# A change to a kernel

A Trainium2 kernel in raw Bass. Each change is traced through the code before it is run; then its result is given, and at the end why.

## The inputs

From the reference program:

~~~python
D_MODEL = 1024
BATCH = 1
SEQ = 128
DEPTH = 2
DEC_BATCH = 1
DEC_SEQ = 512
PAST_LEN = 128
GRID_W = 64
EPS = 1e-6
ROPE_BASE = 10000.0
Q_BLOCK = 128
N_BRANCH = 4
BRANCH_W = D_MODEL // 4
NA_HEADS = 4
NA_HEAD_DIM = 64
NA_KH = 8
NA_KW = 16
MLA_HEADS = 4
MLA_NOPE = 64
MLA_ROPE = 32
MLA_V = 64
MLA_Q_RANK = 384
MLA_KV_RANK = 256
DF_HEADS = 4
DF_HD = 32
DF_V = 64
SSM_HEADS = 4
SSM_P = 64
SSM_GROUPS = 2
SSM_N = 64
SSM_CONV = 3
SSM_CHUNK = 128
SSM_CONV_DIM = SSM_HEADS * SSM_P + 2 * SSM_GROUPS * SSM_N
N_EXPERTS = 16
EXPERT_FF = 1024
CAP_FACTOR = 2
IN_WIDTHS = (NA_HEADS * NA_HEAD_DIM, NA_HEADS * NA_HEAD_DIM, NA_HEADS * NA_HEAD_DIM,
             MLA_Q_RANK, MLA_KV_RANK, MLA_ROPE,
             DF_HEADS * 2 * DF_HD, DF_HEADS * 2 * DF_HD, DF_HEADS * DF_V,
             SSM_HEADS * SSM_P, SSM_HEADS * SSM_P, SSM_GROUPS * SSM_N, SSM_GROUPS * SSM_N, 2 * SSM_HEADS,
             N_BRANCH * D_MODEL)
IN_WIDTH = sum(IN_WIDTHS)
~~~

The reference program's inputs, by name, type and shape:

~~~text
x_prompt: float32 [1, 128, 1024]
x_sample: float32 [1, 512, 1024]
cache_na_k: float32 [1, 2, 128, 4, 64]
cache_na_v: float32 [1, 2, 128, 4, 64]
cache_mla_ckv: float32 [1, 2, 128, 256]
cache_mla_krope: float32 [1, 2, 128, 32]
cache_df_k: float32 [1, 2, 128, 4, 2, 32]
cache_df_v: float32 [1, 2, 128, 4, 64]
state_ssm: float32 [1, 2, 2, 4, 64, 64]
c: float32 [1, 1024]
c_ctx: float32 [1024]
mod_w: float32 [2, 1024, 6144]
mod_b: float32 [2, 6144]
norm1_g: float32 [2, 1024]
norm2_g: float32 [2, 1024]
w_in: float32 [2, 1024, 7080]
na_rel_bias: float32 [2, 4, 15, 31]
mla_q_norm_g: float32 [2, 384]
mla_kv_norm_g: float32 [2, 256]
mla_w_uq: float32 [2, 384, 384]
mla_w_ukv: float32 [2, 256, 512]
df_lambda: float32 [2, 4, 32]
df_subln_g: float32 [2, 64]
ssm_conv_w: float32 [2, 3, 512]
ssm_conv_b: float32 [2, 512]
ssm_dt_bias: float32 [2, 2, 4]
ssm_a_log: float32 [2, 2, 4]
ssm_d: float32 [2, 4]
ssm_norm_g: float32 [2, 256]
w_branch: float32 [2, 4, 256, 1024]
w_out: float32 [2, 1024, 1024]
router_w: float32 [2, 1024, 16]
exp_w_gate: float32 [2, 16, 1024, 1024]
exp_w_up: float32 [2, 16, 1024, 1024]
exp_w_down: float32 [2, 16, 1024, 1024]
final_norm_g: float32 [1024]
~~~

## The kernel

This version passes the check below. Parts that the changes do not touch are left out, as marked.

~~~python
import math
from contextlib import ExitStack, contextmanager
import numpy as np
import concourse.bass as bass
from concourse import mybir
F32 = mybir.dt.float32
F32R = mybir.dt.float32r
ALU = mybir.AluOpType
ACT = mybir.ActivationFunctionType
AXX = mybir.AxisListType.X
P = 128
D = 1024
KD = D // P
SAMPLE, PROMPT, CTX = 512, 128, 128
T = SAMPLE + PROMPT
NT = T // P
# ... lines 17 to 19 left out
GRID_W = 64
# ... lines 21 to 26 left out
SLOTS = CAP_S + CAP_P
# ... lines 28 to 35 left out
class Count:
    def __init__(self, sem):
        self.sem, self.n = sem, 0
# ... lines 39 to 42 left out
    def link(self, eng, ins):
        self.mark(ins)
        eng.wait_ge(self.sem, self.n)
class Load:
    def __init__(self, sem):
        self.sem, self.n = sem, 0
# ... lines 49 to 58 left out
        def sem(name):
            s = own.enter_context(nc.semaphore(name))
            sems.append(s.num)
            return s
        def sb(name, shape, dt=F32):
            return own.enter_context(nc.sbuf_tensor(name, shape, dt))
# ... lines 65 to 75 left out
C_ID, C_LE, C_GE, C_ROT, C_BLK, C_ONE, C_SLOT, C_WIN = 0, 128, 256, 384, 512, 640, 768, 768 + SLOTS
C_COS = C_WIN + GRID_W
C_SIN = C_COS + SAMPLE
C_TOK = C_SIN + SAMPLE
C_PAIR = C_TOK + NT
C_END = C_PAIR + 2
# ... lines 82 to 94 left out
def build(nc, io):
    with ExitStack() as whole:
        def sb(name, shape, dt=F32):
            return whole.enter_context(nc.sbuf_tensor(name, shape, dt))
        g = {}
        g["ps"] = whole.enter_context(nc.psum_tensor("ps", [P, 8, 512], F32))
        g["cst"] = sb("cst", [P, C_END])
# ... lines 102 to 113 left out
        with nc.sbuf_tensor("mod_raw", MOD_RAW, F32) as place:
# ... lines 115 to 118 left out
        with nc.Fori(0, DEPTH) as layer:
# ... lines 120 to 125 left out
                tensor(heads, "sz", [P, 2, T])
                tensor(heads, "dtr", [P, NT, 8])
                with ExitStack() as attn:
                    tensor(attn, "kt", [P, K_N, KEYS])
                    tensor(attn, "qt", [P, 4, T])
                    tensor(attn, "v", [P, 6, 512])
                    tensor(attn, "cq", [P, 3, T])
                    projections(nc, io, g, layer)
                    in_weights.close()
                    tensor(branches, "br", [P, 4, 2, T], side="right")
                    for name, shape in (("qn", [P, 2, T]), ("qr", [P, T]), ("kn", [P, 2, KEYS]), ("mv", [P, 6, 256]),
                                        ("bias", [P, HEADS, 16, GRID_W])):
                        tensor(attn, name, shape)
                    latent_heads(nc, io, g, layer)
                    attention(nc, io, g, layer)
                tensor(branches, "merge_raw", MERGE_RAW, side="right")
                ssm(nc, io, g, layer)
                heads.close()
                merge(nc, io, g, layer)
            norm(nc, g, "n2", g["gs2"], g["mod"][:, 24:32, :])
            with ExitStack() as moe:
                tensor(moe, "expert_raw", EXPERT_RAW)
                tensor(moe, "rows", [SLOTS, NE], mybir.dt.uint32)
                tensor(moe, "weight", [SLOTS, NE])
                with ExitStack() as route:
                    for name, shape in (("htok", [P, NT, D]), ("pos", [P, NT, NE]), ("aff", [P, NT, NE])):
                        tensor(route, name, shape)
                    router(nc, io, g, layer)
                    choose(nc, io, g)
                experts(nc, io, g, layer)
            add_experts(nc, io, g, layer)
        with nc.sbuf_tensor("mod_raw_last", MOD_RAW, F32):
            finish(nc, io, g)
MOD_RAW = [P, 4, KD, 512]
IN_RAW, MERGE_RAW, EXPERT_RAW = [P, 2, KD, 2 * P + 4], [P, 2, KD + 2, 2 * P], [P, 4, KD, 512]
FEATURE_UNITS = FEATURE_CHUNKS // 2
def load_mod(sp, io, g, layer, n):
    src = io["mod_w"][bass.ds(layer, 1)] if not isinstance(layer, int) else io["mod_w"][layer:layer + 1]
    sp.dma_start(g["mod_raw"][:, n % 4], src.rearrange("l (k p) n -> p (l k) n", p=P)[:, :, n * 512:(n + 1) * 512]).then_inc(
        g["mod_raw_loaded"][n % 4], 16)
def in_unit(i):
    return (i * 2 * P, 2 * P) if i < FEATURE_UNITS else (M_V + (i - FEATURE_UNITS) * IN_RAW[3], IN_RAW[3])
def load_in(sp, io, g, layer, i):
    c, n = in_unit(i)
    sp.dma_start(g["in_raw"][:, i % 2, :, 0:n], layer_row(io["w_mix"], layer).rearrange("(k p) n -> p k n", p=P)[:, :, c:c + n]).then_inc(
        g["in_raw_loaded"][i % 2], 16)
GATE_UNITS, OUT_UNITS = 4 * KD // 2, KD // 2
def merge_loads(i):
    return 32 if i < GATE_UNITS else 16
def load_merge(sp, io, g, layer, i):
    raw, loaded, W = g["merge_raw"][:, i % 2], g["merge_raw_loaded"][i % 2], MERGE_RAW[3]
    if i < GATE_UNITS:
        w_gate = layer_row(io["w_in"], layer)[:, O_GATE:IN_W].rearrange("(k p) n -> p k n", p=P)
        n, c = divmod(i * W, D)
        sp.dma_start(raw[:, 0:KD], w_gate[:, :, i * W:(i + 1) * W]).then_inc(loaded, 16)
        w_branch = layer_row(io["w_branch"], layer).rearrange("n (k p) d -> n p k d", p=P)
        sp.dma_start(raw[:, KD:KD + 2], w_branch[n][:, :, c:c + W]).then_inc(loaded, 16)
    else:
        c = (i - GATE_UNITS) * W
        sp.dma_start(raw[:, 0:KD], layer_row(io["w_out"], layer).rearrange("(k p) n -> p k n", p=P)[:, :, c:c + W]).then_inc(loaded, 16)
EXPERT_UNITS = 6
def load_expert(sp, io, g, layer, e, matrix, half, slot):
    src = io[("exp_w_gate", "exp_w_up", "exp_w_down")[matrix]][bass.ds(layer, 1)]
    src = src[:, e:e + 1] if isinstance(e, int) else src[:, bass.ds(e, 1)]
    columns = slice(half * 512, (half + 1) * 512)
    sp.dma_start(g["expert_raw"][:, slot], src.rearrange("l e (k p) n -> p (l e k) n", p=P)[:, :, columns]).then_inc(
        g["expert_raw_loaded"][slot], 16)
def begin(nc, io, g):
    with stage(nc) as (block, sem, sb):
        sb("mod_raw_begin", MOD_RAW)
        start_loads = Load(sem("start_loads"))
        @block.sync
        def _(sp):
            start_loads.start(sp, g["cst"][:], io["cst"])
            start_loads.start(sp, g["x"][:], io["x"])
            start_loads.start(sp, g["cond"][:], io["cond"])
            start_loads.start(sp, g["fin"][:], io["fin"])
            for n in range(MOD_RAW[1]):
                load_mod(sp, io, g, 0, n)
            sp.wait_ge(start_loads.sem, start_loads.total)
# ... lines 206 to 280 stand in the diff
                                         vec[:, V_MODB:V_MODB + 48].unsqueeze(2).broadcast_to([P, 48, 2]), ALU.add))
            for gs, first, gain in ((g["gs1"], 8, V_N1), (g["gs2"], 32, V_N2)):
                silu.mark(v.scalar_tensor_tensor(
                    out=gs[:], in0=mod[:, first:first + 8, :], scalar=1.0,
                    in1=vec[:, gain:gain + 8].unsqueeze(2).broadcast_to([P, KD, 2]), op0=ALU.add, op1=ALU.mult))
def norm(nc, g, name, gain, shift, fetch=None, store=None):
    ps, x, h, cst = g["ps"], g["x"], g["h"], g["cst"]
    with stage(nc) as (block, sem, sb):
        sq = sb(name + "_sq", [P, 4, T])
        ms = sb(name + "_ms", [P, T])
        root = sb(name + "_root", [P, T])
        rstd = sb(name + "_rstd", [P, T])
        xn = sb(name + "_xn", [P, 4, T])
        sq_ready, sq_used, ms_ready, root_ready, rstd_ready, xn_ready, h_ready = (
            sem(name + s) for s in ("_sq_ready", "_sq_used", "_ms_ready", "_root_ready", "_rstd_ready", "_xn_ready", "_h_ready"))
        h_prompt_ready, stored = sem(name + "_h_prompt_ready"), sem(name + "_stored")
        @block.sync
        def _(sp):
            if fetch:
                fetch(sp)
            if store is not None:
                for k in range(KD):
                    sp.wait_ge(h_ready, k + 1)
                    sp.dma_start(store[:, k], h[:, k]).then_inc(stored, 16)
                sp.wait_ge(stored, 16 * KD)
        @block.scalar
        def _(act):
            for k in range(KD):
                if k >= 4:
                    act.wait_ge(sq_used, k - 3)
                act.activation(sq[:, k % 4], x[:, k], ACT.Square).then_inc(sq_ready, 1)
            act.wait_ge(ms_ready, 1)
            act.activation(root[:], ms[:], ACT.Sqrt).then_inc(root_ready, 1)
            if shift is not None:
                for k in range(KD):
                    act.wait_ge(xn_ready, k + 1)
                    act.activation(h[:, k, 0:SAMPLE], xn[:, k % 4, 0:SAMPLE], ACT.Identity,
                                   bias=shift[:, k, 0:1], scale=gain[:, k, 0:1]).then_inc(h_ready, 1)
        @block.gpsimd
        def _(pool):
            if shift is not None:
                for k in range(KD):
                    pool.wait_ge(xn_ready, k + 1)
                    pool.tensor_scalar(h[:, k, SAMPLE:T], xn[:, k % 4, SAMPLE:T], gain[:, k, 1:2], shift[:, k, 1:2],
                                       ALU.mult, ALU.add).then_inc(h_prompt_ready, 1)
        @block.tensor
        def _(pe):
            for k in range(KD):
                pe.wait_ge(sq_ready, k + 1)
                pe.matmul(ps[:, 0, :], cst[:, C_ONE:C_ONE + P], sq[:, k % 4, 0:SAMPLE], start=(k == 0), stop=(k == KD - 1))
                pe.matmul(ps[:, 1, 0:PROMPT], cst[:, C_ONE:C_ONE + P], sq[:, k % 4, SAMPLE:T],
                          start=(k == 0), stop=(k == KD - 1)).then_inc(sq_used, 1)
        @block.vector
        def _(v):
            v.wait_ge(sq_used, KD)
            v.tensor_scalar(ms[:], ps[:, 0:2].rearrange("p a b -> p (a b)")[:, 0:T], 1.0 / D, EPS, ALU.mult, ALU.add).then_inc(ms_ready, 1)
            v.wait_ge(root_ready, 1)
            v.reciprocal(rstd[:], root[:]).then_inc(rstd_ready, 1)
            v.wait_ge(rstd_ready, 1)
            for k in range(KD):
                if shift is None:
                    v.scalar_tensor_tensor(out=h[:, k], in0=x[:, k], scalar=gain[:, k:k + 1], in1=rstd[:],
                                           op0=ALU.mult, op1=ALU.mult).then_inc(h_ready, 1)
                else:
                    if k >= 4:
                        v.wait_ge(h_ready, k - 3)
                        v.wait_ge(h_prompt_ready, k - 3)
                    v.tensor_tensor(xn[:, k % 4], x[:, k], rstd[:], ALU.mult).then_inc(xn_ready, 1)
def projections(nc, io, g, layer):
    ps, h = g["ps"], g["h"]
    kt, qt, v_sb, sx, sz = g["kt"], g["qt"], g["v"], g["sx"], g["sz"]
    raw, raw_loaded = g["in_raw"], g["in_raw_loaded"]
    RAW, SPLIT, WV = 2, 2, IN_RAW[3]
    NU = FEATURE_UNITS + 2
    HALF = T // 2
    HALVES = ((0, HALF, 0), (HALF, T, 1))
    def key(c):
        return [(kt[:, c, 0:HALF], 0, HALF, 0), (kt[:, c, HALF:SAMPLE], HALF, SAMPLE, 1), (kt[:, c, OWN_P:KEYS], SAMPLE, T, 1)]
    def conv(c):
        return [(sx[:, c, SX_S:SX_S + HALF], 0, HALF, 0), (sx[:, c, SX_S + HALF:SX_S + SAMPLE], HALF, SAMPLE, 1),
# ... lines 361 to 369 left out
    with stage(nc) as (block, sem, sb):
        whi = sb("in_w_hi", [P, SPLIT, KD, WV], F32R)
        wlo = sb("in_w_lo", [P, SPLIT, KD, WV], F32R)
        h_hi = sb("in_h_hi", [P, KD, T], F32R)
        h_lo = sb("in_h_lo", [P, KD, T], F32R)
        h_hi_ready, h_lo_ready, w_hi_ready, w_lo_ready, ctx_loaded, chunk_done, copied_v, copied_a, pads = (
# ... lines 376 to 379 left out
        def _(sp):
            ctx.start(sp, kt[:, :, SAMPLE:OWN_P], layer_row(io["ctx_k"], layer))
            ctx.start(sp, v_sb[:, 4, :], layer_row(io["ctx_v"], layer))
            for i in range(RAW, NU):
                sp.wait_ge(w_lo_ready, i - RAW + 1)
# ... lines 385 to 387 left out
        def _(pe):
# ... lines 389 to 391 left out
            for i in range(FEATURE_CHUNKS):
                s, b = (i // 2) % SPLIT, 2 * (i % 4)
                cols = slice((i % 2) * P, (i % 2 + 1) * P)
                if i % 2 == 0:
                    pe.wait_ge(w_lo_ready, i // 2 + 1)
                free_pair(i)
                for k in range(KD):
                    if i == 0:
                        pe.wait_ge(h_lo_ready, k + 1)
                    for a, z, o in HALVES:
                        dst = ps[:, b + o, 0:HALF]
                        pe.matmul(dst, whi[:, s, k, cols], h_hi[:, k, a:z], start=(k == 0), stop=False)
                        pe.matmul(dst, whi[:, s, k, cols], h_lo[:, k, a:z], start=False, stop=False)
                        last = pe.matmul(dst, wlo[:, s, k, cols], h_hi[:, k, a:z], start=False, stop=(k == KD - 1))
                last.then_inc(chunk_done, 1)
            pe.wait_ge(w_lo_ready, NU)
            for t in range(NT):
# ... lines 409 to 412 left out
                for k in range(KD):
                    for o in range(2):
                        s, dst = (FEATURE_UNITS + o) % SPLIT, ps[:, b + o, 0:WV]
                        pe.matmul(dst, h_hi[:, k, toks], whi[:, s, k, :], start=(k == 0), stop=False)
                        pe.matmul(dst, h_hi[:, k, toks], wlo[:, s, k, :], start=False, stop=False)
                        last = pe.matmul(dst, h_lo[:, k, toks], whi[:, s, k, :], start=False, stop=(k == KD - 1))
# ... lines 419 to 440 left out
        def _(v):
            def split_lo(i):
                v.wait_ge(w_hi_ready, i + 1)
                n = width(i)
                v.tensor_tensor(wlo[:, i % SPLIT, :, 0:n], raw[:, i % RAW, :, 0:n],
                                whi[:, i % SPLIT, :, 0:n].bitcast(F32), ALU.subtract).then_inc(w_lo_ready, 1)
            split_lo(0)
            for k in range(KD):
                v.wait_ge(h_hi_ready, k + 1)
                v.tensor_tensor(h_lo[:, k], h[:, k], h_hi[:, k].bitcast(F32), ALU.subtract).then_inc(h_lo_ready, 1)
# ... lines 451 to 453 left out
        def _(act):
            def split_hi(i):
                act.wait_ge(raw_loaded[i % RAW], layer * (16 * NU // RAW) + 16 * (i // RAW + 1))
# ... lines 457 to 459 left out
                act.activation(whi[:, i % SPLIT, :, 0:n], raw[:, i % RAW, :, 0:n], ACT.Copy).then_inc(w_hi_ready, 1)
            split_hi(0)
            for k in range(KD):
                act.activation(h_hi[:, k], h[:, k], ACT.Copy).then_inc(h_hi_ready, 1)
            split_hi(1)
            copy_out(act, 1, lambda o, i: act.activation(o, i, ACT.Copy), copied_a, split_hi)
# ... lines 466 to 470 left out
def latent_heads(nc, io, g, layer):
    ps, cst, vec, kt, qt, cq = g["ps"], g["cst"], g["vec"], g["kt"], g["qt"], g["cq"]
    qn, qr, kn, mv = g["qn"], g["qr"], g["kn"], g["mv"]
    SPLIT = ((0, SAMPLE, 0), (SAMPLE, T, OWN_P))
    def pair(b, n=T):
        return ps[:, b:b + 2].rearrange("p a b -> p (a b)")[:, 0:n]
    with stage(nc) as (block, sem, sb):
# ... lines 478 to 484 left out
        sq_ready, sums_done, ms_ready, root_ready, out_done = (
# ... lines 486 to 514 left out
        def _(pool):
            pool.wait_ge(bias_loaded, 16)
            flat = g["bias"][:].rearrange("p a b c -> p (a b) c")
            pool.tensor_tensor(flat, flat, cst[:, C_WIN:C_WIN + GRID_W].unsqueeze(1).broadcast_to([P, HEADS * 16, GRID_W]),
                               ALU.add).then_inc(bias_ready, 1)
        @block.scalar
        def _(act):
# ... lines 522 to 529 left out
            for i in range(NU):
                act.wait_ge(up_done, i + 1)
                for dst, a, z in units[i][0]:
                    act.activation(dst, pair(2 * (i % 3), z), ACT.Copy).then_inc(up_copied, 1)
        @block.tensor
        def _(pe):
            def turn_rotary(r):
                if r >= 2:
                    pe.wait_ge(rotated, 3 * (r - 2) + 2)
                pe.matmul(ps[:, 6 + r % 2, :], cst[:, C_ROT:C_ROT + P], rots[r], start=True, stop=True).then_inc(turned, 1)
# ... lines 540 to 542 left out
            for b, chunks in ((0, (0, 1, 2)), (2, (3, 4))):
                for a, z, bank in ((0, SAMPLE, b), (SAMPLE, T, b + 1)):
                    for c in chunks:
                        last = pe.matmul(ps[:, bank, 0:z - a], cst[:, C_ONE:C_ONE + P], sq[:, c, a:z],
                                         start=(c == chunks[0]), stop=(c == chunks[-1]))
            last.then_inc(sums_done, 1)
# ... lines 549 to 567 left out
        def _(v):
            def rotate(r):
# ... lines 570 to 573 left out
                v.tensor_tensor(xc[:, r % 2], buf, cst[:, C_COS:C_COS + SAMPLE], ALU.mult).then_inc(rotated, 1)
                v.tensor_tensor(xs[:, r % 2], ps[:, 6 + r % 2, :], cst[:, C_SIN:C_SIN + SAMPLE], ALU.mult).then_inc(rotated, 1)
# ... lines 576 to 579 left out
            v.wait_ge(sums_done, 1)
# ... lines 581 to 584 left out
            normed.link(v, v.reciprocal(rstd[:, 0], rstd[:, 0]))
# ... lines 586 to 588 left out
            normed.link(v, v.reciprocal(rstd[:, 1], rstd[:, 1]))
# ... lines 590 to 596 left out
def attention(nc, io, g, layer):
    ps, cst, vec, kt, qt, br = g["ps"], g["cst"], g["vec"], g["kt"], g["qt"], g["br"]
# ... lines 599 to 649 left out
    with stage(nc) as (block, sem, sb):
# ... lines 651 to 669 left out
        def _(pe):
# ... lines 671 to 689 left out
            def turn(u):
# ... lines 691 to 693 left out
                for b in range(length(u) // P):
                    last = pe.transpose(ps[:, 4:6].rearrange("p a b -> p (a b)")[:, b * P:(b + 1) * P],
                                        prob[:, u % 4, b * P:(b + 1) * P], cst[:, C_ID:C_ID + P])
# ... lines 697 to 719 left out
        def _(act):
# ... lines 721 to 734 left out
            def copy_turned(u):
# ... lines 736 to 740 left out
                act.activation(pt[:, o % 4, 0:n], ps[:, 4:6].rearrange("p a b -> p (a b)")[:, 0:n],
                               ACT.Copy).then_inc(turned_copied, 1)
# ... lines 743 to 751 left out
        def _(v):
            lam = vec[:, V_LAM:V_LAM + 128].rearrange("p (a b d) -> p a b d", a=2, b=2)
            chain.link(v, v.tensor_tensor(lp[:], lam[:, :, 0, :], lam[:, :, 1, :], ALU.mult))
            v.tensor_reduce(ls[:], lp[:], AXX, ALU.add).then_inc(lam_sum_ready, 1)
            v.wait_ge(lam_exp_ready, 1)
            chain.link(v, v.tensor_tensor(ld[:], le[:, 1:2], le[:, 0:1], ALU.subtract))
            chain.link(v, v.tensor_tensor(neglam[:], ld[:], vec[:, V_LI:V_LI + 1], ALU.subtract))
# ... lines 759 to 769 left out
            def maximum(u):
# ... lines 771 to 779 left out
                chain.link(v, v.tensor_reduce(mx[:, u % 4:u % 4 + 1], src, AXX, ALU.max))
                v.tensor_scalar(nm[:, u % 4:u % 4 + 1], mx[:, u % 4:u % 4 + 1], -1.0 if x["biased"] else -x["scale"],
                                None, ALU.mult).then_inc(neg_max_ready, 1)
            def normalise(u):
# ... lines 784 to 786 left out
                chain.link(v, v.reciprocal(r, rowsum[:, u % 4:u % 4 + 1]))
                if x["comp"] == 1:
                    chain.link(v, v.tensor_tensor(r, r, neglam[:, 0:1], ALU.mult))
# ... lines 790 to 794 left out
            def copy_out(p):
                rows = out_rows(p)
                x = units[ends(p)[0]]
                v.wait_ge(pair_out_done, p + 1)
                v.tensor_copy(br[rows, x["branch"], x["hd"] // 2, x["t"] * P:(x["t"] + 1) * P],
                              ps[rows, out_bank(p), 0:P]).then_inc(pair_out_copied, 1)
# ... lines 801 to 811 left out
def ssm(nc, io, g, layer):
    ps, cst, vec, sx, sz, br = g["ps"], g["cst"], g["vec"], g["sx"], g["sz"], g["br"]
# ... lines 814 to 816 left out
    with stage(nc) as (block, sem, sb):
# ... lines 818 to 865 left out
        def _(act):
# ... lines 867 to 877 left out
            for t in range(NT):
                act.wait_ge(tok_turned, t + 1)
                act.activation(xtok[:, t, :], ps[:, t % 2, 0:384], ACT.Copy).then_inc(tok_copied, 1)
            def repeat(s):
# ... lines 882 to 884 left out
                act.activation(arep[:, s % 2], a8[:, t, 4 * dr:4 * dr + 4].unsqueeze(2).broadcast_to([P, 4, P]),
                               ACT.Copy).then_inc(rep_ready, 1)
# ... lines 887 to 917 left out
        def _(pe):
            pe.wait_ge(df_sq_ready, 1)
            for c in range(2):
                pe.matmul(ps[:, 4 + 2 * c, :], cst[:, C_BLK:C_BLK + P], dsq[:, c, 0:SAMPLE], start=True, stop=True)
                last = pe.matmul(ps[:, 5, c * PROMPT:(c + 1) * PROMPT], cst[:, C_BLK:C_BLK + P], dsq[:, c, SAMPLE:T], start=True, stop=True)
            last.then_inc(df_sums_done, 1)
            pe.wait_ge(conv_silu, 1)
            for t in range(NT):
                if t >= 2:
                    pe.wait_ge(tok_copied, t - 1)
                for c in range(3):
                    last = pe.transpose(ps[:, t % 2, c * P:(c + 1) * P], xc[:, c, pcol(t):pcol(t) + P], cst[:, C_ID:C_ID + P])
                last.then_inc(tok_turned, 1)
            pe.wait_ge(a_ready, 1)
            for dr, tri in ((0, C_LE), (1, C_GE)):
                last = pe.matmul(ps[:, 2, 20 * dr:20 * dr + 20].rearrange("p (a b) -> p a b", a=NT), cst[:, tri:tri + P],
# ... lines 934 to 945 left out
            def decays(s):
# ... lines 947 to 950 left out
                for hd in range(4):
                    last = pe.matmul(along(s)[:, hd, :], arep[:, s % 2, hd, :], cst[:, tri:tri + P], start=True, stop=True)
# ... lines 953 to 972 left out
            for a, z, bank in ((0, SAMPLE, 0), (SAMPLE, T, 1)):
                for c in range(2):
                    last = pe.matmul(ps[:, bank, 0:z - a], cst[:, C_ONE:C_ONE + P], ysq[:, c, a:z], start=(c == 0), stop=(c == 1))
            last.then_inc(ysum_done, 1)
        @block.vector
        def _(v):
            link = lambda ins: chain.link(v, ins)
            link(v.tensor_tensor(dtu[:], g["dtr"][:], vec[:, V_DTB:V_DTB + 8].unsqueeze(1).broadcast_to([P, NT, 8]), ALU.add))
            link(v.tensor_scalar(dtn[:], dtu[:], -1.0, None, ALU.mult))
            v.tensor_tensor(dtn[:], dtu[:], dtn[:], ALU.min).then_inc(dt_arg, 1)
            for c in range(4):
# ... lines 984 to 989 left out
                link(v.tensor_scalar(xc[:, c], sx[:, c, 0:CW], w[0], vec[:, V_CB + c:V_CB + c + 1], ALU.mult, ALU.add))
                link(v.scalar_tensor_tensor(out=xc[:, c], in0=sx[:, c, 1:1 + CW], scalar=w[1], in1=xc[:, c], op0=ALU.mult, op1=ALU.add))
                ins = v.scalar_tensor_tensor(out=xc[:, c], in0=sx[:, c, 2:2 + CW], scalar=w[2], in1=xc[:, c], op0=ALU.mult, op1=ALU.add)
# ... lines 993 to 998 left out
            def scale_df(c):
                link(v.reciprocal(drstd[:, c], drstd[:, c]))
# ... lines 1001 to 1003 left out
            link(v.tensor_scalar(sub[:], vec[:, V_SUB:V_SUB + 1], vec[:, V_LI + 1:V_LI + 2], None, ALU.mult))
            scale_df(0)
            v.wait_ge(conv_tanh, 1)
            link(v.tensor_scalar(th[:], th[:], 0.5, 0.5, ALU.mult, ALU.add))
            v.tensor_tensor(xc[:], xc[:], th[:], ALU.mult).then_inc(conv_silu, 1)
            v.wait_ge(dt_ln, 1)
            link(v.scalar_tensor_tensor(out=dt[:], in0=dtu[:], scalar=0.0, in1=dtl[:], op0=ALU.max, op1=ALU.add))
# ... lines 1011 to 1013 left out
            link(v.tensor_scalar(thz[:], thz[:], 0.5, 0.5, ALU.mult, ALU.add))
            link(v.tensor_tensor(sz[:], sz[:], thz[:], ALU.mult))
# ... lines 1016 to 1024 left out
            for t in range(NT):
                v.wait_ge(bc_done, t + 1)
                for dr, tri in ((0, C_LE), (1, C_GE)):
                    last = v.tensor_tensor(gm[:, t, dr], ps[:, bc_banks(t)[0]:bc_banks(t)[1] + 1, 0:P],
                                           cst[:, tri:tri + P].unsqueeze(1).broadcast_to([P, 2, P]), ALU.mult)
                last.then_inc(bc_read, 1)
            link(v.memset(state[:, 1], 0.0))
# ... lines 1032 to 1043 left out
            def mixing(s):
# ... lines 1045 to 1047 left out
                link(v.tensor_tensor(we[:, h], we[:, h], dt[:, t, 4 * dr:4 * dr + 4], ALU.mult))
# ... lines 1049 to 1055 left out
            def update(s):
# ... lines 1057 to 1063 left out
                for gr in range(2):
                    lo = 64 * gr
                    for m in range(2):
                        hd = 2 * gr + m
                        st = state[lo:lo + 64, t // 4, dr, m, :]
                        ins = v.scalar_tensor_tensor(out=st, in0=st, scalar=e0[lo:lo + 64, s % 3, hd, lc:lc + 1],
# ... lines 1070 to 1086 left out
            link(v.reciprocal(yroot, yroot))
# ... lines 1088 to 1090 left out
def merge(nc, io, g, layer):
    ps, x, h, br, mod = g["ps"], g["x"], g["h"], g["br"], g["mod"]
    raw, raw_loaded = g["merge_raw"], g["merge_raw_loaded"]
    RAW, SPLIT, PER = 2, 2, 2
    NU = GATE_UNITS + OUT_UNITS
    chunks = [(n, d) for n in range(4) for d in range(KD)]
    NC = len(chunks)
# ... lines 1098 to 1104 left out
    with stage(nc) as (block, sem, sb):
        whi = sb("merge_w_hi", [P, SPLIT, KD + 2, P], F32R)
        wlo = sb("merge_w_lo", [P, SPLIT, KD + 2, P], F32R)
# ... lines 1108 to 1115 left out
        (h_hi_ready, h_lo_ready, br_hi_ready, br_lo_ready, w_hi_ready, w_lo_ready, added, mix_hi_ready, mix_lo_ready,
         gate_done, proj_done, tanh_done, gated, out_done, x_added) = (
            sem("merge_" + n) for n in (
                "h_hi_ready", "h_lo_ready", "br_hi_ready", "br_lo_ready", "w_hi_ready", "w_lo_ready", "added", "mix_hi_ready",
                "mix_lo_ready", "gate_done", "proj_done", "tanh_done", "gated", "out_done", "x_added"))
        chain = Count(sem("merge_vector_chain"))
        total = sum(merge_loads(i) for i in range(0, NU, RAW))
        loaded = [sum(merge_loads(b) for b in range(i % RAW, i + 1, RAW)) for i in range(NU)]
        assert total == loaded[-1] == loaded[-2]
        def chunk_weights(split, c):
            rows = KD + 2 if c < NC else KD
            return split[:, c % SPLIT, 0:rows], raw[:, c // PER % RAW, 0:rows, (c % PER) * P:(c % PER + 1) * P]
# ... lines 1128 to 1130 left out
        def _(sp):
            for i in range(RAW, NU):
                sp.wait_ge(w_lo_ready, PER * (i - RAW + 1))
                load_merge(sp, io, g, layer, i)
        @block.tensor
        def _(pe):
# ... lines 1137 to 1140 left out
            for u, (n, d) in enumerate(chunks):
                s = u % SPLIT
                pe.wait_ge(w_lo_ready, u + 1)
                if u >= 2:
                    pe.wait_ge(tanh_done, u - 1)
                for k in range(KD):
                    if u == 0:
                        pe.wait_ge(h_lo_ready, k + 1)
                    for a, z, o in HALVES:
                        last = product(ps[:, 2 * (u % 2) + o, 0:z - a], h_hi[:, k, a:z], h_lo[:, k, a:z],
                                       whi[:, s, k, :], wlo[:, s, k, :], k == 0, k == KD - 1)
# ... lines 1152 to 1156 left out
                for k in range(2):
                    for a, z, o in HALVES:
                        last = product(ps[:, 4 + 2 * (u % 2) + o, 0:z - a], bm_hi[:, 2 * n + k, a:z], bm_lo[:, 2 * n + k, a:z],
                                       whi[:, s, KD + k, :], wlo[:, s, KD + k, :], k == 0, k == 1)
                last.then_inc(proj_done, 1)
            for d in range(KD):
                s = (NC + d) % SPLIT
                pe.wait_ge(w_lo_ready, NC + d + 1)
# ... lines 1165 to 1168 left out
                else:
                    pe.wait_ge(tanh_done, NC - 1 + d)
                for k in range(KD):
                    if d == 0:
                        pe.wait_ge(mix_lo_ready, k + 1)
                    for a, z, o in HALVES:
                        last = product(ps[:, 2 * (d % 4) + o, 0:z - a], bm_hi[:, mix_slot(k), a:z], bm_lo[:, mix_slot(k), a:z],
                                       whi[:, s, k, :], wlo[:, s, k, :], k == 0, k == KD - 1)
                last.then_inc(out_done, 1)
        @block.scalar
        def _(act):
            def split_hi(c):
                act.wait_ge(raw_loaded[c // PER % RAW], layer * total + loaded[c // PER])
# ... lines 1182 to 1186 left out
                hi, src = chunk_weights(whi, c)
                act.activation(hi, src, ACT.Copy).then_inc(w_hi_ready, 1)
            def mix_split_hi(d):
# ... lines 1190 to 1192 left out
                act.activation(bm_hi[:, mix_slot(d)], mix[:, d], ACT.Copy).then_inc(mix_hi_ready, 1)
            split_hi(0)
            for k in range(KD):
                act.activation(h_hi[:, k], h[:, k], ACT.Copy).then_inc(h_hi_ready, 1)
            for k in range(KD):
                act.activation(bm_hi[:, k], flat_br[:, k], ACT.Copy).then_inc(br_hi_ready, 1)
            split_hi(1)
            for u, (n, d) in enumerate(chunks):
# ... lines 1201 to 1205 left out
                act.activation(halves(th[:, u % 3]), pair(2 * (u % 2)), ACT.Tanh, scale=0.5).then_inc(tanh_done, 1)
# ... lines 1207 to 1213 left out
        def _(v):
            def split_lo(c):
                v.wait_ge(w_hi_ready, c + 1)
                (lo, src), (hi, _) = chunk_weights(wlo, c), chunk_weights(whi, c)
                v.tensor_tensor(lo, src, hi.bitcast(F32), ALU.subtract).then_inc(w_lo_ready, 1)
            def mix_split_lo(d):
                v.wait_ge(mix_hi_ready, d + 1)
                v.tensor_tensor(bm_lo[:, mix_slot(d)], mix[:, d], bm_hi[:, mix_slot(d)].bitcast(F32), ALU.subtract).then_inc(mix_lo_ready, 1)
            chain.mark(v.tensor_scalar(half_gate[:], mod[:, 16:16 + KD, :], 0.5, None, ALU.mult))
            split_lo(0)
            for k in range(KD):
                v.wait_ge(h_hi_ready, k + 1)
                v.tensor_tensor(h_lo[:, k], h[:, k], h_hi[:, k].bitcast(F32), ALU.subtract).then_inc(h_lo_ready, 1)
            for k in range(KD):
                v.wait_ge(br_hi_ready, k + 1)
                v.tensor_tensor(bm_lo[:, k], flat_br[:, k], bm_hi[:, k].bitcast(F32), ALU.subtract).then_inc(br_lo_ready, 1)
            split_lo(1)
            for u, (n, d) in enumerate(chunks):
                v.wait_ge(tanh_done, u + 1)
# ... lines 1233 to 1251 left out
def router(nc, io, g, layer):
    ps, cst, h, htok, pos, aff = g["ps"], g["cst"], g["h"], g["htok"], g["pos"], g["aff"]
    with stage(nc) as (block, sem, sb):
# ... lines 1255 to 1267 left out
        rw_loaded, rows_done, rows_copied, logits_done, tok_turned, tok_copied, arg_ready, exp_done, aff_ready, aff_turned, slot_ready, slot_turned = (
            sem("router_" + n) for n in ("w_loaded", "rows_done", "rows_copied", "logits_done", "tok_turned", "tok_copied", "arg_ready", "exp_done",
# ... lines 1270 to 1290 left out
        def _(pe):
# ... lines 1292 to 1295 left out
            last.then_inc(rows_done, 1)
            for t in range(NT):
                if t == 1:
                    pe.wait_ge(rows_copied, 1)
                    for tt in range(NT):
                        last = pe.transpose(ps[:, 6, NE * tt:NE * tt + NE], logit_rows[:, tt * P:(tt + 1) * P], cst[0:NE, C_ID:C_ID + NE])
# ... lines 1302 to 1304 left out
                for k in range(KD):
                    last = pe.transpose(ps[:, 2 * (t % 2) + k // 4, (k % 4) * P:(k % 4 + 1) * P],
                                        h[:, k, t * P:(t + 1) * P], cst[:, C_ID:C_ID + P])
                last.then_inc(tok_turned, 1)
                if t == 1:
                    pe.wait_ge(aff_ready, 1)
                    for tt in range(NT):
                        last = pe.transpose(ps[0:NE, 4 + tt // 4, (tt % 4) * P:(tt % 4 + 1) * P], aff[:, tt, 0:NE], cst[:, C_ID:C_ID + P])
                    last.then_inc(aff_turned, 1)
            pe.wait_ge(slot_ready, 1)
            for t in range(NT):
                last = pe.transpose(ps[:, 7, NE * t:NE * t + NE], slot[:, t * P:(t + 1) * P], cst[0:NE, C_ID:C_ID + NE])
            last.then_inc(slot_turned, 1)
        @block.scalar
        def _(act):
            act.wait_ge(arg_ready, 1)
            act.activation(e[:], e[:], ACT.Exp).then_inc(exp_done, 1)
            for t in range(NT):
                act.wait_ge(tok_turned, t + 1)
                act.activation(htok[:, t, :], ps[:, 2 * (t % 2):2 * (t % 2) + 2].rearrange("p a b -> p (a b)"),
                               ACT.Copy).then_inc(tok_copied, 1)
        @block.vector
        def _(v):
            link = lambda ins: chain.link(v, ins)
            logits = ps[:, 6, 0:NT * NE].rearrange("p (a b) -> p a b", a=NT)
            chain.mark(v.memset(ones[:], 1.0))
            v.wait_ge(rows_done, 1)
            v.tensor_copy(logit_rows[:], ps[0:NE, 4:6].rearrange("p a b -> p (a b)")[:, 0:T]).then_inc(rows_copied, 1)
            v.wait_ge(logits_done, 1)
            link(v.tensor_reduce(mx[:], logits, AXX, ALU.max))
            v.tensor_tensor(e[:], logits, mx[:].unsqueeze(2).broadcast_to([P, NT, NE]), ALU.subtract).then_inc(arg_ready, 1)
            v.wait_ge(exp_done, 1)
            link(v.tensor_reduce(su[:], e[:], AXX, ALU.add))
            link(v.reciprocal(rc[:], su[:]))
            v.tensor_tensor(aff[:, :, 0:NE], e[:], rc[:].unsqueeze(2).broadcast_to([P, NT, NE]), ALU.mult).then_inc(aff_ready, 1)
            v.wait_ge(aff_turned, 1)
            link(v.tensor_copy(left[:], ps[0:NE, 4:6].rearrange("p a b -> p (a b)")[:, 0:T]))
            for a, z, cap, off in ((0, SAMPLE, CAP_S, 0.0), (SAMPLE, T, CAP_P, float(CAP_S))):
                for _r in range(cap // 8):
                    link(v.max(out=top[:], in_=left[:, a:z]))
                    link(v.match_replace(out=left[:, a:z], in_to_replace=top[:], in_values=left[:, a:z], imm_value=-1.0))
                link(v.tensor_scalar(chosen[:, a:z], left[:, a:z], 0.0, None, ALU.is_lt))
                link(v.tensor_tensor_scan(cum[:, a:z], ones[:, a:z], chosen[:, a:z], 0.0, ALU.mult, ALU.add))
                link(v.scalar_tensor_tensor(out=slot[:, a:z], in0=cum[:, a:z], scalar=off, in1=chosen[:, a:z],
# ... lines 1349 to 1352 left out
class LoopCount:
    def __init__(self, sem, i, per, base=0):
        self.sem, self.i, self.per, self.base, self.n = sem, i, per, base, 0
# ... lines 1356 to 1358 left out
    def link(self, eng, ins):
        self.mark(ins)
        eng.wait_ge(self.sem, self.i * self.per + (self.base + self.n))
def choose(nc, io, g):
    ps, cst, htok, pos, aff = g["ps"], g["cst"], g["htok"], g["pos"], g["aff"]
    rows, weight = g["rows"], g["weight"]
    with stage(nc) as (block, sem, sb):
        info = sb("tok_info", [P, NT, NE, 4], F32R)
        pick = sb("pick", [P, 4, NT, SLOTS], F32R)
        info_ready, pick_ready, picked, slots_done = (
            sem("choose_" + n) for n in ("info_ready", "pick_ready", "picked", "slots_done"))
        @block.vector
        def _(v):
            v.tensor_copy(info[:, :, :, 0], cst[:, C_TOK:C_TOK + NT].unsqueeze(2).broadcast_to([P, NT, NE]))
            v.tensor_copy(info[:, :, :, 3], cst[:, C_TOK:C_TOK + NT].unsqueeze(2).broadcast_to([P, NT, NE]))
            v.tensor_copy(info[:, :, :, 1], aff[:, :, 0:NE]).then_inc(info_ready, 1)
            v.wait_ge(info_ready, 1)
            v.tensor_tensor(info[:, :, :, 2], aff[:, :, 0:NE], info[:, :, :, 1].bitcast(F32), ALU.subtract).then_inc(info_ready, 1)
            for e in range(NE):
                if e >= 4:
                    v.wait_ge(picked, e - 3)
                v.tensor_tensor(pick[:, e % 4], cst[:, C_SLOT:C_SLOT + SLOTS].unsqueeze(1).broadcast_to([P, NT, SLOTS]),
                                pos[:, :, e:e + 1].broadcast_to([P, NT, SLOTS]), ALU.is_equal).then_inc(pick_ready, 1)
            v.wait_ge(picked, NE)
            found = ps[0:SLOTS, 0, 0:4 * NE].rearrange("p (a b) -> p a b", b=4)
            v.tensor_copy(rows[:], found[:, :, 0])
            v.tensor_reduce(weight[:], found[:, :, 1:3], AXX, ALU.add).then_inc(slots_done, 1)
        @block.tensor
        def _(pe):
            pe.wait_ge(info_ready, 2)
            for e in range(NE):
# ... lines 1390 to 1393 left out
                last.then_inc(picked, 1)
def experts(nc, io, g, layer):
    ps, cst, rows, weight = (g[n] for n in ("ps", "cst", "rows", "weight"))
    RAW, SPLIT, KH = EXPERT_RAW[1], 4, KD // 2
# ... lines 1398 to 1400 left out
    raw, raw_loaded = g["expert_raw"], g["expert_raw_loaded"]
# ... lines 1402 to 1409 left out
    with stage(nc) as (block, sem, sb):
        whi = sb("w_hi", [P, SPLIT, KH, 512], F32R)
        wlo = sb("w_lo", [P, SPLIT, KH, 512], F32R)
# ... lines 1413 to 1433 left out
        def _(sp):
            def load(e, matrix, half, slot):
                load_expert(sp, io, g, layer, e, matrix, half, slot)
            def expert(e, q, j, before_last, last_one):
                if last_one:
                    return
                for u in range(UNITS):
                    sp.wait_ge(lo_ready, halves(e, u + 1))
                    slot = part(j, u) % RAW
# ... lines 1443 to 1455 left out
        def _(pool):
            def gather(e):
                pool.indirect_dma_start(out=xe[:, e % 2, :], out_offset=None, in_=io["tok_rows"],
                                        in_offset=bass.IndirectOffsetOnAxis(rows[:, e:e + 1], 0)).then_inc(xe_loaded[e % 2], 16)
# ... lines 1460 to 1462 left out
            for e in range(NE):
# ... lines 1464 to 1467 left out
                pool.indirect_dma_start(out=io["sum_rows"], out_offset=bass.IndirectOffsetOnAxis(rows[:, e:e + 1], 0),
# ... lines 1469 to 1472 left out
        def _(pe):
            def turn_tokens(q, j):
                pe.wait_ge(xe_loaded[j], layer * (8 * NE) + (q * 16 + 16))
                for k in range(KD):
                    last = pe.transpose(ps[:, 4 + k // 4, (k % 4) * SLOTS:(k % 4 + 1) * SLOTS], xe[:, j, k * P:(k + 1) * P],
                                        cst[0:SLOTS, C_ID:C_ID + SLOTS])
                last.then_inc(xe_turned, 1)
            def unit(e, j, u, bank, hi, lo):
                for kh in range(2):
                    s = (2 * part(j, u) + kh) % SPLIT
                    pe.wait_ge(lo_ready, halves(e, u) + (kh + 1))
                    for k in range(KH * kh, KH * kh + KH):
                        w = k % KH
                        pe.matmul(ps[0:SLOTS, bank, :], hi[:, k, :], whi[:, s, w, :], start=(k == 0), stop=False)
                        pe.matmul(ps[0:SLOTS, bank, :], hi[:, k, :], wlo[:, s, w, :], start=False, stop=False)
                        last = pe.matmul(ps[0:SLOTS, bank, :], lo[:, k, :], whi[:, s, w, :], start=False, stop=(k == KD - 1))
                    last.then_inc(split_free, 1)
            def turn_hidden(e):
                pe.wait_ge(hid_ready, e + 1)
                pe.wait_ge(ye_ready, e + 1)
                for k in range(KD):
                    last = pe.transpose(ps[:, 6 + k // 4, (k % 4) * SLOTS:(k % 4 + 1) * SLOTS], hid[:, k * P:(k + 1) * P],
                                        cst[0:SLOTS, C_ID:C_ID + SLOTS])
# ... lines 1496 to 1520 left out
        def _(act):
            def split_hi(e, q, j, u):
                i = part(j, u)
                act.wait_ge(raw_loaded[i % RAW], layer * (16 * NE * UNITS // RAW) + (q * (16 * 2 * UNITS // RAW) + 16 * (i // RAW + 1)))
                for kh in range(2):
                    act.wait_ge(split_free, halves(e, u) + (kh + 1))
                    act.activation(whi[:, (2 * i + kh) % SPLIT], raw[:, i % RAW, KH * kh:KH * kh + KH], ACT.Copy).then_inc(hi_ready, 1)
            def tokens_hi(nth, j):
                act.wait_ge(xe_turned, nth)
                act.activation(xhi[:, j].rearrange("p (a b) c -> p a (b c)", a=2), turned(4), ACT.Copy).then_inc(xhi_ready, 1)
# ... lines 1531 to 1533 left out
            def expert(e, q, j, before_last, last_one):
# ... lines 1535 to 1539 left out
                act.activation(hhi[:].rearrange("p (a b) c -> p a (b c)", a=2), turned(6), ACT.Copy).then_inc(hhi_ready, 1)
# ... lines 1541 to 1550 left out
                act.activation(ye[:, j, :], pair(6, SLOTS, D), ACT.Copy, scale=weight[:, bass.ds(e, 1)] if not isinstance(e, int)
# ... lines 1552 to 1564 left out
        def _(v):
            def split_lo(e, j, u):
                i = part(j, u)
                for kh in range(2):
                    s = (2 * i + kh) % SPLIT
                    v.wait_ge(hi_ready, halves(e, u) + (kh + 1))
                    v.tensor_tensor(wlo[:, s], raw[:, i % RAW, KH * kh:KH * kh + KH], whi[:, s].bitcast(F32),
                                    ALU.subtract).then_inc(lo_ready, 1)
            def tokens_lo(nth, j):
                v.wait_ge(xhi_ready, nth)
                v.tensor_tensor(xlo[:, j].rearrange("p (a b) c -> p a (b c)", a=2), turned(4),
                                xhi[:, j].bitcast(F32).rearrange("p (a b) c -> p a (b c)", a=2), ALU.subtract).then_inc(xlo_ready, 1)
# ... lines 1577 to 1579 left out
            def expert(e, q, j, before_last, last_one):
# ... lines 1581 to 1590 left out
                v.tensor_tensor(hlo[:].rearrange("p (a b) c -> p a (b c)", a=2), turned(6),
                                hhi[:].bitcast(F32).rearrange("p (a b) c -> p a (b c)", a=2), ALU.subtract).then_inc(hlo_ready, 1)
# ... lines 1593 to 1610 left out
def add_experts(nc, io, g, layer):
    ps, cst, x, mod = g["ps"], g["cst"], g["x"], g["mod"]
    with stage(nc) as (block, sem, sb):
        sb("mod_raw_end", MOD_RAW)
# ... lines 1615 to 1618 left out
        def _(sp):
            for t in range(NT):
                sp.dma_start(tok[:, t, :], io["sum_rows"][t * P:(t + 1) * P, :]).then_inc(loaded[t], 16)
            for n in range(MOD_RAW[1]):
                load_mod(sp, io, g, (layer + 1) % DEPTH, n)
        @block.tensor
        def _(pe):
            for t in range(NT):
# ... lines 1627 to 1629 left out
                for k in range(KD):
                    last = pe.transpose(ps[:, 2 * (t % 4) + k // 4, (k % 4) * P:(k % 4 + 1) * P],
                                        tok[:, t, k * P:(k + 1) * P], cst[:, C_ID:C_ID + P])
# ... lines 1633 to 1643 left out
def finish(nc, io, g):
    def wait_mod(sp):
        for n in range(MOD_RAW[1]):
            sp.wait_ge(g["mod_raw_loaded"][n], 16 * (DEPTH * 3 + 1))
    norm(nc, g, "nf", g["fin"], None, fetch=wait_mod, store=io["y"])
def constants():
    c = np.zeros((P, C_END), np.float32)
    i, j = np.arange(P)[:, None], np.arange(P)[None, :]
    c[:, C_ID:C_ID + P] = i == j
# ... lines 1653 to 1665 left out
    at = np.where(f[:, None] < quarter, (tok // GRID_W)[None, :], (tok % GRID_W)[None, :]).astype(np.float32)
    angle = at * inv[f % quarter][:, None]
    c[:, C_COS:C_COS + SAMPLE] = np.cos(angle)
    c[:, C_SIN:C_SIN + SAMPLE] = np.sin(angle)
    c[:, C_PAIR:C_PAIR + 2] = i % 2 == j[:, 0:2]
    c[:, C_TOK:C_TOK + NT] = np.arange(NT)[None, :] * P + np.arange(P)[:, None]
    return c
def lay_out(a):
# ... lines 1674 to 1681 left out
    o = {"cst": constants()}
# ... lines 1683 to 1702 left out
    rows = []
    for i in range(L):
        rows.append(np.concatenate([
            feat(a["cache_na_k"][0, i].reshape(CTX, 256), 2), feat(a["cache_df_k"][0, i].reshape(CTX, 256), 2),
            feat(a["cache_mla_ckv"][0, i], 2), feat(np.tile(a["cache_mla_krope"][0, i], (1, 4)), 1)], axis=1))
    o["ctx_k"] = np.stack(rows)
# ... lines 1709 to 1744 left out
~~~

## The check

Each version is built for the chip and then run in the instruction-level simulator with its race detector on. The run must end, and the outputs must be finite and agree with the reference within bounds. A version can fail by a data race, a semaphore race, a deadlock, NaN or inf, wrong values, a read of memory that it has not written, or a refusal by the build. The simulator fills memory that was never written with NaN and refuses most reads of bytes that still belong to an earlier tile.

## Change 1, to the kernel above

~~~diff
--- before.py
+++ after.py
@@ -206,75 +206,55 @@
 def modulation(nc, io, g, layer):
     ps, vec, mod, cst = g["ps"], g["vec"], g["mod"], g["cst"]
     raw, raw_loaded = g["mod_raw"], g["mod_raw_loaded"]
-    NCH, RAW, SPLIT, KH = 12, MOD_RAW[1], 4, KD // 2
+    NCH, RAW, GROUPS_N = 12, MOD_RAW[1], 4
     with stage(nc) as (block, sem, sb):
         sb("mod_raw_place", MOD_RAW)
-        whi = sb("mod_w_hi", [P, SPLIT, KH, 512], F32R)
-        wlo = sb("mod_w_lo", [P, SPLIT, KH, 512], F32R)
         th = sb("mod_tanh", [P, KD, 2])
         th2 = sb("mod_tanh_gated", [P, KD, 2])
         sc = sb("mod_sc", [P, KD, 2])
-        scs = sb("mod_sc_split", [P, KD, 4], F32R)
-        rows = sb("mod_rows", [4, NCH * 512])
+        rows = sb("mod_rows", [P, NCH, P])
         vec_loaded = sem("vec_loaded")
-        w_hi_ready, w_lo_ready, half_done, tanh_done, rows_done, cols_done = (
-            sem(n) for n in ("mod_w_hi_ready", "mod_w_lo_ready", "mod_half_done", "mod_tanh_done", "mod_rows_done", "mod_cols_done"))
+        sums_done, tanh_done, rows_done, cols_done = (
+            sem(n) for n in ("mod_sums_done", "mod_tanh_done", "mod_rows_done", "mod_cols_done"))
         silu = Count(sem("mod_silu"))
         @block.sync
         def _(sp):
             sp.dma_start(vec[:], layer_row(io["vec"], layer)).then_inc(vec_loaded, 16)
             for n in range(RAW, NCH):
-                sp.wait_ge(w_lo_ready, 2 * (n - RAW + 1))
+                sp.wait_ge(sums_done, n - RAW + 1)
                 load_mod(sp, io, g, layer, n)
         @block.scalar
         def _(act):
             act.activation(th[:], g["cond"][:], ACT.Tanh, scale=0.5).then_inc(tanh_done, 1)
-            for n in range(NCH):
-                act.wait_ge(raw_loaded[n % RAW], layer * (16 * NCH // RAW) + 16 * (n // RAW + 1))
-                for i in (2 * n, 2 * n + 1):
-                    if i >= SPLIT:
-                        act.wait_ge(half_done, i - SPLIT + 1)
-                    act.activation(whi[:, i % SPLIT], raw[:, n % RAW, KH * (i % 2):KH * (i % 2 + 1)], ACT.Copy).then_inc(w_hi_ready, 1)
         @block.tensor
         def _(pe):
-            pe.wait_ge(silu.sem, 4)
+            pe.wait_ge(silu.sem, 3)
             def columns(n):
                 pe.wait_ge(rows_done, n + 1)
-                for j in range(4 * n, 4 * n + 4):
-                    last = pe.matmul(ps[:, 7, 2 * j:2 * j + 2], rows[:, j * P:(j + 1) * P], cst[0:4, C_PAIR:C_PAIR + 2],
-                                     start=True, stop=True)
-                last.then_inc(cols_done, 1)
+                picked = cst[:, C_ID:C_ID + P].rearrange("p (j r) -> p j r", j=GROUPS_N)[:, :, 0:2]
+                pe.matmul(ps[:, 7, 8 * n:8 * n + 8].rearrange("p (j r) -> p j r", j=GROUPS_N), rows[:, n, :], picked,
+                          start=True, stop=True).then_inc(cols_done, 1)
             for n in range(NCH):
-                if n >= 4:
-                    pe.wait_ge(rows_done, n - 3)
-                for i in (2 * n, 2 * n + 1):
-                    pe.wait_ge(w_lo_ready, i + 1)
-                    for kk in range(KH):
-                        k = KH * (i % 2) + kk
-                        pe.matmul(ps[0:4, n % 4, :], scs[:, k, :], whi[:, i % SPLIT, kk, :], start=(k == 0), stop=False)
-                        last = pe.matmul(ps[0:4, n % 4, :], scs[:, k, :], wlo[:, i % SPLIT, kk, :], start=False, stop=(k == KD - 1))
-                    last.then_inc(half_done, 1)
+                pe.wait_ge(raw_loaded[n % RAW], layer * (16 * NCH // RAW) + 16 * (n // RAW + 1))
+                if n >= 2:
+                    pe.wait_ge(rows_done, n - 1)
+                for k in range(KD):
+                    for j in range(GROUPS_N):
+                        last = pe.matmul(ps[32 * j:32 * j + 2, n % 2, 0:P], sc[:, k, :], raw[:, n % RAW, k, j * P:(j + 1) * P],
+                                         start=(k == 0), stop=(k == KD - 1))
+                last.then_inc(sums_done, 1)
                 if n >= 1:
                     columns(n - 1)
             columns(NCH - 1)
         @block.vector
         def _(v):
+            silu.link(v, v.memset(ps[:, 0:2, 0:P], 0.0))
             v.wait_ge(tanh_done, 1)
             silu.link(v, v.scalar_tensor_tensor(out=th2[:], in0=th[:], scalar=1.0, in1=g["cond"][:], op0=ALU.add, op1=ALU.mult))
             silu.link(v, v.tensor_scalar(sc[:], th2[:], 0.5, None, ALU.mult))
-            silu.link(v, v.tensor_copy(scs[:, :, 0:2], sc[:]))
-            silu.link(v, v.tensor_tensor(scs[:, :, 2:4], sc[:], scs[:, :, 0:2].bitcast(F32), ALU.subtract))
-            def copy_rows(n):
-                v.wait_ge(half_done, 2 * n + 2)
-                v.tensor_copy(rows[:, n * 512:(n + 1) * 512], ps[0:4, n % 4, :]).then_inc(rows_done, 1)
             for n in range(NCH):
-                for i in (2 * n, 2 * n + 1):
-                    v.wait_ge(w_hi_ready, i + 1)
-                    v.tensor_tensor(wlo[:, i % SPLIT], raw[:, n % RAW, KH * (i % 2):KH * (i % 2 + 1)],
-                                    whi[:, i % SPLIT].bitcast(F32), ALU.subtract).then_inc(w_lo_ready, 1)
-                if n >= 1:
-                    copy_rows(n - 1)
-            copy_rows(NCH - 1)
+                v.wait_ge(sums_done, n + 1)
+                v.tensor_copy(rows[:, n, :], ps[:, n % 2, 0:P]).then_inc(rows_done, 1)
             v.wait_ge(cols_done, NCH)
             v.wait_ge(vec_loaded, 16)
             silu.link(v, v.tensor_tensor(mod[:], ps[:, 7, 0:96].rearrange("p (a b) -> p a b", b=2),
~~~

### Trace

1. The diff, hunk by hunk, all inside `modulation`.
- Constants: `SPLIT`, `KH` go; `GROUPS_N = 4`. `NCH` = 12, `RAW` = 4 stay.
- Buffers: `whi`, `wlo`, `scs` go; `rows` changes from `[4, 6144]` to `[P, 12, P]`.
- Semaphores: `w_hi_ready`, `w_lo_ready`, `half_done` go; `sums_done` is new.
- SP: the reload of a `raw` slot waits on `sums_done`.
- ACT: the split loop goes, with its waits on `raw_loaded` and `half_done`.
- PE: first wait is `silu.sem` 3; `columns` is one matmul into bank 7; the sums go to `ps[32 * j:32 * j + 2, n % 2, 0:P]` from fp32 `sc` and `raw`.
- DVE: new `memset` of banks 0 and 1; two `scs` links go; one copy per chunk into `rows[:, n, :]`.

2. Removed waits. The wait on `raw_loaded` moves to PE with the same value. Layer 0: n = 0 waits slot 0 for 16, n = 5 slot 1 for 32, n = 11 slot 3 for 48. Layer 1 adds 16·12/4 = 48, so n = 0 waits for 64. Each slot gets three loads per layer: one from `begin` or `add_experts`, two from SP here. `finish` waits 16·(2·3+1) = 112, which agrees. The waits on `w_hi_ready`, `w_lo_ready` and `half_done` guarded buffers that are gone.

3. Can a reload overwrite `raw` while PE reads it? `sp.wait_ge(sums_done, n - RAW + 1)`: load 4 into slot 0 waits for 1, load 11 into slot 3 waits for 8, the end of chunk 7. The increment sits on the last matmul of the chunk, and the Trainium skill, TensorE: Matmul & The Clock Gate, states that matmuls start and end in program order. PE is now the only reader of `raw`. The same wait keeps two DMAs off one `raw_loaded` semaphore at once, since chunk n−4 already waited for the earlier load.

4. The `silu` count. DVE links `memset` (1), `th2` (2), `sc` (3). `pe.wait_ge(silu.sem, 3)` is met by the write of `sc`. Each `link` waits for its own instruction, so the memset is complete before the increment to 3 and before the first matmul into bank 0. `mark` is left out; the old code had four links and waited for 4, so one per link. The next increment comes after `v.wait_ge(cols_done, NCH)`, long after PE passed its wait.

5. The memset. It writes fp32 zeros from VectorE into PSUM, a 4-byte dtype, partitions 0 to 127, columns 0:128 of banks 0 and 1. It is the first DVE instruction of the stage and has no wait. Are earlier users of those banks finished? The body of `stage` is left out, and with it the ordering between stages. Inside this stage no other engine touches those banks before step 4's wait.

6. Do four groups in one bank clear each other's written-bits? At k = 0 the four matmuls j = 0..3 all carry `start=True` into bank n % 2, on partitions 0–1, 32–33, 64–65, 96–97. The Trainium skill, PSUM — Partial Sum Buffer, states that a first matmul clears the bits of its bank only on the quadrants it writes, that groups in different quadrants are independent, and that different column tiles may use one bank together. With M = 2 each matmul writes one quadrant, its own. So k = 1..7 accumulate. The same page warns that the bits are also set on the idle partitions 2..31 of a quadrant with data untouched; no matmul here writes those partitions. Chunk n+2 restarts with `start=(k == 0)` and overwrites.

7. Operand legality. `sc[:, k, :]` is `[128, 2]` stationary, `raw[:, n % RAW, k, j * P:(j + 1) * P]` is `[128, 128]` moving, both fp32 in SBUF from partition 0; the output is `[2, 128]`. The Trainium skill, TensorE page, gives the output's start partition as the column tile, at 0, 32, 64 or 96, and reports a 4×4 packing. Starts 0, 32, 64, 96 fit that list. Its bus table carries a note about quadrant 3, about a field that moved on trn2. Whether the builder takes start 96 with fp32 operands is not settled by the printed lines. fp32 matmuls already appear in `norm` with `cst` and `sq`.

8. Bank reuse between PE and DVE. The copy of chunk n waits `sums_done` ≥ n+1. PE rewrites bank n % 2 after `rows_done` ≥ n−1, the copy of chunk n−2: n = 2 waits 1, n = 11 waits 10, the copy of chunk 9 in bank 1. While DVE reads bank 0 for chunk 0, PE writes bank 1, then waits in `columns(0)` for `rows_done` ≥ 1. No bank has two engines at once.

9. Does the copy read unwritten bytes? `ps[:, n % 2, 0:P]` covers all 128 partitions, and matmuls write eight. The other 120 hold the zeros of the memset, which covers exactly those columns and banks, and is rerun in each layer. So `rows[:, n, :]` is finite everywhere, and the zeros of the identity meet no NaN or inf. Each `rows` slice is written once and read after `pe.wait_ge(rows_done, n + 1)`.

10. Values. `rows[32j + r, n, m]` is condition r at feature n·512 + j·128 + m. `picked[p, j, r]` is identity column 32j + r, shape `[128, 4, 2]`. The product gives out[m, j, r] = `rows[32j + r, n, m]` at column 8n + 2j + r. The old code wrote column 2J + r with J = 4n + j for feature J·128 + m, the same number. Columns run 0..7 for n = 0 and 88..95 for n = 11, filling `ps[:, 7, 0:96]`. Each `start=True` clears bits in bank 7, never data, and nothing accumulates there. The fp32 product replaces the hi and lo split of the same operands.

11. Deadlock? PE chunk n needs copy n−2 and load n; load n needs chunk n−4; copy n needs chunk n; `columns(n - 1)` needs copy n−1. All point backwards. `sums_done`, `rows_done`, `cols_done` each end at 12. Space shrinks: `rows` goes from 24 KiB to 6 KiB per partition, and the 32 KiB each of `whi` and `wlo` are freed.

12. Weighing. No race, count or index fault was found. The riskiest new access is the full-height copy out of banks 0 and 1, closed by `silu.link(v, v.memset(ps[:, 0:2, 0:P], 0.0))`. What remains possible, not shown, is a refusal of the output at partition 96 or of the strided `picked`, and below that a different treatment of written-bits across quadrants. The version is expected to pass.

Verdict before the run: it passes the check (chance of passing: 74 in 100).

### Result

The version passed the check. It also gave the right result on a Trainium2 chip.

## Why change 1 passed

A near version failed with a data race:

~~~text
PsumBankConflict: PSUM bank conflict (core 0): PE WRITE(ps) and the earlier PE WRITE(ps) both use PSUM bank 7, partitions 0-31, and nothing orders them: the earlier instruction is PE instruction #65 and engine PE is only synchronized with PE instructions through #32. PSUM collision: two Tensor Engine matmuls from different row tiles (stationary operands at SBUF partitions 0 and 32, tiling mode 32x128) write the same PSUM bank quadrant (partitions 0-127 and 0-127) without ordering. The PE array runs different row tiles of one tiling mode concurrently; on trn2 this is NRT error 1004 (PSUM_COLLISION) at 4 or more fp32 columns per matmul and silently wrong sums at 1-2 columns.
[cut]
~~~

From that version to this one:

~~~diff
--- before.py
+++ after.py
@@ -232,9 +232,7 @@
             def columns(n):
                 pe.wait_ge(rows_done, n + 1)
-                for j in range(GROUPS_N):
-                    at = 2 * (GROUPS_N * n + j)
-                    last = pe.matmul(ps[:, 7, at:at + 2], rows[32 * j:32 * j + 2, n, :],
-                                     cst[32 * j:32 * j + 2, C_ID + 32 * j:C_ID + 32 * j + 2], start=True, stop=True)
-                last.then_inc(cols_done, 1)
+                picked = cst[:, C_ID:C_ID + P].rearrange("p (j r) -> p j r", j=GROUPS_N)[:, :, 0:2]
+                pe.matmul(ps[:, 7, 8 * n:8 * n + 8].rearrange("p (j r) -> p j r", j=GROUPS_N), rows[:, n, :], picked,
+                          start=True, stop=True).then_inc(cols_done, 1)
             for n in range(NCH):
                 pe.wait_ge(raw_loaded[n % RAW], layer * (16 * NCH // RAW) + 16 * (n // RAW + 1))
~~~

The riskiest place is `columns`, which turns the rows held on partitions 32j and 32j + 1 into columns of bank 7. The near version issued four matmuls per chunk with stationary operands `rows[32 * j:32 * j + 2, n, :]`. Their starts at 0, 32, 64 and 96 make four row tiles, and all write `ps[:, 7, at:at + 2]` with no wait between them. The message names two such writers: stationary operands at partitions 0 and 32, bank 7, PE instruction #65, likely j = 0 and j = 1 of `columns(0)`. The rule comes from the message and from the PSUM page cited in step 6: different row tiles may not use one bank together, and at 1–2 columns the sums go wrong silently. Here each matmul has 2 columns.

The passing version issues one matmul with the full-height `rows[:, n, :]` from partition 0 and the strided `picked`, so all writers of bank 7 share one row tile. That operand also reads the 120 partitions no matmul writes, which `v.memset(ps[:, 0:2, 0:P], 0.0)` sets to zero before the copy. Dropping the memset: not run. The sums into banks 0 and 1 differ in column tile only, which that page allows.

The trace in hindsight. One sentence of step 2 is false: not every wait on `w_lo_ready` and `half_done` guarded a buffer that is gone. `sp.wait_ge(w_lo_ready, 2 * (n - RAW + 1))` guarded the reload of `raw`, and `v.wait_ge(half_done, 2 * n + 2)` guarded the copy of the sums out of PSUM. Both became waits on `sums_done`, which steps 3 and 8 check correctly. The other steps hold. Steps 6, 9 and 10 decided the forecast: separate quadrants for the four groups, the memset under the full-height copy, and column 8n + 2j + r matching the old layout. The trace never asked whether the writers of bank 7 come from different row tiles, the risk that the near version shows; the single full-height matmul closes it. The build, the check and the chip run settle the doubts of steps 7 and 12: output at partition 96 in fp32, the strided `picked`, and the written-bits per quadrant. Step 4 inferred the left-out `mark`, and step 5 left the ordering in `stage` open.

To carry over. When a change packs small matmuls into one PSUM bank, list the SBUF start partition of each stationary operand and the PSUM start partition of each output. Different output quadrants may share the bank, while different row tiles of one tiling mode writing the same bank quadrant need a wait or an explicit drain between them, or one row tile for all the writers, as with a single full-height matmul.
